# A change to a kernel

A Trainium2 kernel in Tile. Each change is traced through the code before it is run; then its result is given, and at the end why.

## The inputs

From the reference program:

~~~python
D_MODEL = 1024
BATCH = 1
SEQ = 512
DEPTH = 2
HEAD_DIM = 64
EPS = 1e-6
NEG_INF = -1e30
A_HEADS = 8
A_BRANCHES = ((128, 1), (512, 4), (2048, 16))
T5_BUCKETS = 32
T5_MAX_DIST = 1024
B_HEADS = 8
B_Q_RANK = 768
B_KV_RANK = 256
B_NOPE = 64
B_ROPE = 32
B_V = 64
ROPE_BASE = 10000.0
ATTN_BLOCK = 128
C_GROUPS = 8
C_GROUP_W = 64
C_CHUNK = 128
C_WIDTH = C_GROUPS * C_GROUP_W
D_HEADS = 8
GRID_W = 64
NA_ROWS = 8
NA_COLS = 16
FFN_HIDDEN = -(-8 * D_MODEL // (3 * 256)) * 256
A_WIDTH = A_HEADS * HEAD_DIM
D_WIDTH = D_HEADS * HEAD_DIM
EVEN_IN = 3 * A_WIDTH + B_Q_RANK + B_KV_RANK + B_ROPE
EVEN_MIX = A_WIDTH + B_HEADS * B_V
ODD_IN = 2 * C_WIDTH + 3 * D_WIDTH
ODD_MIX = C_WIDTH + D_WIDTH
N_EVEN = (DEPTH + 1) // 2
N_ODD = DEPTH // 2
DEPTH_2 = 1
HEAD_SIZE = 64
D_RWKV = D_MODEL
N_HEADS_RWKV = D_RWKV // HEAD_SIZE
DECAY_RANK = 64
AAA_RANK = 64
GATE_RANK = 128
VRES_RANK = 32
D_CONV = D_MODEL
CONV_WIDTH = 31
D_FF = 4 * D_MODEL
RMS_EPS = 1e-6
LN_EPS = 1e-5
DEPTH_3 = 1
def setup_inputs(seed=0):
    out = dict(first_inputs(seed))
    for name, value in second_inputs(seed + 1).items():
        if name != "x":
            out[name + "_2"] = value
    for name, value in third_inputs(seed + 2).items():
        if name != "x":
            out[name + "_3"] = value
    return out
def setup_inputs(seed=0):
    import zlib
    import numpy as np
    out = dict(_drawn_inputs(seed))
    spreads = {}
    factors = {'w_decay_up_2': 5.265,
     'k_k_2': 2.712,
     'gn_gain_2': 4.637,
     'gn_bias_2': 8.0,
     'conv_b_2': 8.0,
     'conv_ln_gain_2': 4.426,
     'conv_ln_bias_2': 8.0,
     'rel_bias_3': 6.65,
     'norm_mix_g_3': 3.576,
     'm_conv_w_3': 3.237,
     'm_conv_b_3': 200.0,
     'm_norm_g_3': 27.861,
     'da_lambda_3': 8.0,
     'da_norm_g_3': 25.915,
     'norm_ffn_g_3': 4.461,
     'ffn_conv_b_3': 4.79,
     'norm_ple_g_3': 200.0,
     'w_ple_gate_3': 28.744,
     'norm_final_g_3': 24.369,
     'p_3': 8.0,
     'w_ple_3': 8.0}
    for name, (base, spread) in spreads.items():
        noise = np.random.default_rng([zlib.crc32(name.encode()), seed]).standard_normal(out[name].shape)
        drawn = base * np.exp(spread * noise) if base else spread * noise
        out[name] = __import__('jax').numpy.asarray(drawn.astype(out[name].dtype))
    for name, factor in factors.items():
        out[name] = (out[name] * factor).astype(out[name].dtype)
    return out
~~~

## The kernel

This version passes the check below. Parts that the changes do not touch are left out, as marked.

~~~python
import math
from contextlib import ExitStack
import numpy as np
import concourse.bass as bass
import concourse.tile as tile
from concourse import mybir
F32 = mybir.dt.float32
F32R = mybir.dt.float32r
I32 = mybir.dt.int32
AF = mybir.ActivationFunctionType
ALU = mybir.AluOpType
AX = mybir.AxisListType
PSUM = bass.MemoryType.PSUM
T = 512
NB = 4
# ... lines 16 to 19 left out
class Prog:
    def __init__(self, tc, ctx, a, dbg=None):
# ... lines 22 to 28 left out
        self.sp = pool("small", bufs=2)
# ... lines 30 to 37 left out
        self.ones_r = self.cp.tile([128, 128], F32R, name="ones")
        nc.vector.tensor_scalar(out=self.ones_r, in0=self.ident, scalar1=0.0, scalar2=1.0, op0=ALU.mult, op1=ALU.add)
        self.ones = fr(self.ones_r)
# ... lines 41 to 50 left out
    def tmp(self, name, parts=128):
        return self.sp.tile([parts, T], F32, tag="tmp", name=name, bufs=3)
    def sq(self, name):
        return self.sp.tile([128, T], F32, tag="sq", name=name, bufs=2)
    def dump(self, name, ap_or_fn):
        if self.dbg is not None and name in self.dbg:
            ap_or_fn(self.dbg[name])
    def params(self, group, items):
# ... lines 59 to 62 left out
        stages = [self.tmp(f"parst_{group}{i}")[:, 0:128] for i in range(nt)]
# ... lines 64 to 83 left out
    def wsplit(self, n, width, loads, perm=None):
# ... lines 85 to 87 left out
        with self.tc.high_priority():
            raw = self.wp.tile([128, n, width], F32, tag="raw", name="raw")
            for dst, src in loads:
                nc.sync.dma_start(out=dst(raw), in_=src)
            for k in range(0, n, m):
                r = raw[:, k:min(n, k + m), :]
                hi = self.wp.tile([128, min(m, n - k), width], F32R, tag="whi", name="whi", bufs=4)
                lo = self.wp.tile([128, min(m, n - k), width], F32R, tag="wlo", name="wlo", bufs=4)
                parts.append((hi, lo))
# ... lines 97 to 102 left out
    def mm3(self, ps, whi, wlo, xhi, xlo, start, stop):
        nc = self.nc
        first = nc.tensor.matmul(ps, lhsT=whi, rhs=xhi, start=start, stop=False)
        nc.tensor.matmul(ps, lhsT=whi, rhs=xlo, start=False, stop=False)
        nc.tensor.matmul(ps, lhsT=wlo, rhs=xhi, start=False, stop=stop)
        return first
    def issue_after(self, ins, earlier):
        self.tc.add_manual_dep(ins.ins, earlier.ins.name,
                               mybir.DependencyInfo(mybir.DependencyClass.NoSync, mybir.DependencyReason.DATA),
                               reason="issue order")
    def queue_after_sum(self, ins, k):
        if self.norm_ins is not None and k == self.norm_k:
            self.issue_after(ins, self.norm_ins)
            self.norm_ins = None
    def slab(self, W, k0, n, ranges, perm=None):
        width = sum(w for _, w in ranges)
        loads, off = [], 0
        for c0, w in ranges:
            loads.append((lambda t, off=off, w=w: t[:, :, off:off + w],
# ... lines 122 to 124 left out
    def gemm_fm(self, W, kbase, act, groups, evac, perm=None):
        nk = len(act)
        for ranges, tiles in groups:
            pss = [self.pg.tile([128, T], F32, tag="g", name="psg") for _ in tiles]
            step = 2 * (T // sum(w for _, w in ranges)) if len(tiles) < 3 else 2
            for k0 in range(0, nk, step):
                n = min(step, nk - k0)
                w_of = self.slab(W, kbase + k0, n, ranges, perm)
                for mi, (_, off, w) in enumerate(tiles):
# ... lines 134 to 139 left out
            self.last_mm = i
            for mi, (tid, off, w) in enumerate(tiles):
# ... lines 142 to 162 left out
    def split(self, t, c, pool=None, tag="h", gain=None):
        nc = self.nc
        hi, lo = self.hbuf(c, pool, tag)
        if gain is None:
            nc.scalar.copy(hi, t)
            nc.vector.tensor_tensor(out=lo, in0=t, in1=fr(hi), op=ALU.subtract)
        else:
            nc.scalar.activation(out=hi, in_=t, func=AF.Copy, scale=gain)
            self.split_ins = nc.vector.scalar_tensor_tensor(out=lo, in0=t, scalar=gain, in1=fr(hi), op0=ALU.mult, op1=ALU.subtract)
        return hi, lo
    def sqadd(self, ss, t, c, scale=1.0):
        nc = self.nc
        if c == 0:
            nc.scalar.activation(out=ss, in_=t, func=AF.Square, scale=scale)
        else:
# ... lines 178 to 197 stand in the diff
        ps = self.ps("s", "ps_sum")
        for i, ss in enumerate(sss):
            for b in range(NB):
                first = i == 0 and b == 0
                self.sum_ins = nc.tensor.matmul(ps[:, 0:8] if first else ps[:, b * 2:b * 2 + 2],
                                                lhsT=ss[:, b * 128:(b + 1) * 128],
                                                rhs=self.one_z if first else self.ones[:, 0:2],
                                                start=first, stop=i == len(sss) - 1 and b == NB - 1)
                if after is not None:
# ... lines 207 to 223 left out
    def bcast(self, y, pool=None, tag="RSTD"):
        nc = self.nc
        yh = self.sp.tile([128, NB], F32R, tag="bc_h", name="bc_h")
        yl = self.sp.tile([128, NB], F32R, tag="bc_l", name="bc_l")
        nc.vector.tensor_copy(yh, y)
        nc.vector.tensor_tensor(out=yl, in0=y, in1=fr(yh), op=ALU.subtract)
        ps = self.ps("t", "ps_bc")
        for i, v in enumerate((yh, yl)):
            d = self.sp.tile([128, NB, 128], F32R, tag="sq", name="diag")
# ... lines 233 to 238 left out
    def rstd(self, ss, n, eps, bc=True, after=None):
        nc = self.nc
        s = self.colsum(ss, after)
        v = self.sp.tile([128, NB], F32, tag="rs_v", name="rs_v")
        nc.vector.tensor_scalar(out=v, in0=s, scalar1=1.0 / n, scalar2=eps, op0=ALU.mult, op1=ALU.add)
        y = self.rsqrt_col(v)
        return y, (self.bcast(y) if bc else None)
    def norm_in(self, gain):
# ... lines 247 to 253 stand in the diff
        return act, y, R
    def resid(self, tid, ps):
        self.nc.vector.tensor_tensor(out=self.x[tid], in0=self.x[tid], in1=ps, op=ALU.add)
    def load_x(self, src):
        nc = self.nc
        with self.tc.tile_pool(name="xload", bufs=1) as p:
# ... lines 260 to 271 left out
def fm_groups(c0, n, per=4, last=()):
    out, m = [], 0
    sizes = [per] * ((n - sum(last)) // per) + list(last)
    for k in sizes:
        out.append(([(c0 + m * 128, k * 128)], [(m + i, i * 128, 128) for i in range(k)]))
        m += k
    return out
class Block1:
# ... lines 280 to 283 left out
    def attend(self, scores, bias, vt, odd, po):
        nc = self.nc
        PT = self.app.tile([128, NB, T], F32, tag="PT", name="PT", bufs=2)
        for qb in range(NB):
# ... lines 288 to 292 left out
            if bias is not None:
                nc.vector.tensor_tensor_reduce(out=p, in0=ps, in1=bias(qb), scale=1.0, scalar=3.0e38,
                                               op0=ALU.add, op1=ALU.min, accum_out=mn)
                nc.scalar.activation(out=p, in_=p, func=AF.Exp, scale=-1.0, bias=mn, accum_out=den)
            else:
                nc.vector.tensor_reduce(out=mn, in_=ps, axis=AX.X, op=ALU.min)
                nc.scalar.activation(out=p, in_=ps, func=AF.Exp, scale=-1.0, bias=mn, accum_out=den)
# ... lines 300 to 302 left out
            else:
                nc.scalar.activation(out=p, in_=p, func=AF.Copy, scale=den)
# ... lines 305 to 315 left out
    def evac_v(self, v, y):
        nc = self.nc
        def f(b, ps, c0=0):
            nc.scalar.activation(out=v[:, b, c0:c0 + ps.shape[-1]], in_=ps, func=AF.Copy, scale=y[:, b:b + 1])
        return f
    def toeplitz_table(self, tab, onehot, add, nh, name):
# ... lines 322 to 326 left out
        for c in range(0, n, T):
            w = min(T, n - c)
            oh, ad, o = self.tmp("oh")[0:32, 0:w], self.tmp("ad")[0:nh, 0:w], self.tmp("o")[0:nh, 0:w]
# ... lines 330 to 348 left out
    def layer0(self):
        nc, a, tc = self.nc, self.a, self.tc
        with ExitStack() as st:
# ... lines 352 to 376 left out
            ssq = self.sp.tile([128, T], F32, tag="ss", name="ssq")
            sskv = self.sp.tile([128, T], F32, tag="ss", name="sskv")
            cq, kpe = {}, {}
            def ev_c(m, ps):
                if m == 8:
                    t = self.tmp("kpe")
# ... lines 383 to 385 left out
                t = self.tmp("cq")
# ... lines 387 to 394 left out
            gr.append(([(2560, 32)], [(8, 0, 32)]))
# ... lines 396 to 414 left out
            def ev_uq(tid, ps):
# ... lines 416 to 422 left out
                sh = self.tmp("rsh")
                nc.scalar.copy(sh, ps)
                t = self.tmp("rt")
                nc.vector.tensor_tensor(out=t, in0=ps, in1=CR, op=ALU.mult)
                sw = self.tmp("rsw")
# ... lines 428 to 474 left out
            self.gemm_fm(a["ev_w_out"][0], 4, [mix[4 + i] for i in range(4)], fm_groups(0, 8, last=LAST), self.resid)
    def rope(self, t, C, S):
        nc = self.nc
        sw = self.tmp("kswap")[64:96, :]
# ... lines 479 to 484 left out
    def ffn_swiglu(self, layer, extra=None):
# ... lines 486 to 488 left out
        with self.tc.tile_pool(name="ffn", bufs=1) as fp:
            if extra is not None:
                extra = extra(fp)
            for c0, n in ((0, 12), (12, 10)):
                hid = {}
                part = {}
                def ev(tid, ps):
# ... lines 496 to 498 left out
                    if kind == "g":
                        nc.scalar.activation(out=t, in_=t, func=AF.Silu)
                        part[c] = t
                        if extra is not None and c % 4 == 0:
# ... lines 503 to 507 left out
                for c in range(0, n, 2):
                    f = (c0 + c) * 128
                    groups.append(([(f, 256), (2816 + f, 256)],
                                   [(("g", c), 0, 128), (("g", c + 1), 128, 128), (("u", c), 256, 128), (("u", c + 1), 384, 128)]))
                self.gemm_fm(Wgu, 0, act, groups, ev)
                self.gemm_fm(Wd, c0, [hid[c] for c in range(n)], fm_groups(0, 8, last=LAST if c0 else ()), self.resid)
    def layer1(self):
        nc, a, tc = self.nc, self.a, self.tc
        with tc.tile_pool(name="rpb", bufs=1) as p:
# ... lines 517 to 525 left out
        with ExitStack() as st:
# ... lines 527 to 546 left out
            def ev_vs(b, ps):
                nc.scalar.activation(out=v[:, b, :], in_=ps, func=AF.Gelu_apprx_tanh, scale=y[:, b:b + 1])
# ... lines 549 to 577 left out
            Rn = self.tmp("Rn")
# ... lines 579 to 585 left out
            def ev_u(m, ps):
                t = self.tmp("nu")
# ... lines 588 to 593 left out
            for m in range(4):
# ... lines 595 to 600 left out
                t = self.tmp("sg")
# ... lines 602 to 610 left out
            for h in range(8):
# ... lines 612 to 623 left out
                for cb, s0 in enumerate((0, 8, 24, 32)):
# ... lines 625 to 630 left out
                    nc.vector.tensor_tensor_reduce(out=p, in0=ps[:, 0:256], in1=B[:, (cb + 1) // 2 if cb < 3 else 2].rearrange("p a m -> p (a m)"),
                                                   scale=1.0, scalar=3.0e38, op0=ALU.add, op1=ALU.min, accum_out=mn)
                    nc.scalar.activation(out=p, in_=p, func=AF.Exp, scale=-1.0, bias=mn, accum_out=den)
# ... lines 634 to 636 left out
                    else:
                        nc.scalar.activation(out=p, in_=p, func=AF.Copy, scale=den)
# ... lines 639 to 656 left out
            self.gemm_fm(a["od_w_out"][0], 4, [mix[4 + i] for i in range(4)], fm_groups(0, 8, last=LAST), self.resid)
class Block2:
# ... lines 659 to 682 left out
    def modulated(self, R, A, sh):
        nc = self.nc
        act = []
        for c in range(8):
            t = self.tmp("h")
            hi, lo = self.hbuf(c)
            nc.vector.scalar_tensor_tensor(out=t, in0=self.x[c], scalar=A[:, c:c + 1], in1=R, op0=ALU.mult, op1=ALU.mult)
            nc.scalar.activation(out=hi, in_=t, func=AF.Identity, bias=sh[:, c:c + 1])
            self.split_ins = nc.vector.scalar_tensor_tensor(out=lo, in0=t, scalar=sh[:, c:c + 1], in1=fr(hi),
                                                            op0=ALU.add, op1=ALU.subtract)
            act.append((hi, lo))
# ... lines 694 to 716 stand in the diff
        v2 = self.sp.tile([128, NB], F32, tag="rs_v", name="rs_v2")
        nc.vector.tensor_scalar(out=v2, in0=v[:, :, 1], scalar1=-eps1, scalar2=None, op0=ALU.add)
        nc.vector.scalar_tensor_tensor(out=v2, in0=v[:, :, 0], scalar=eps2, in1=v2, op0=ALU.mult, op1=ALU.add)
        def y1(after):
            w = self.sp.tile([128, NB], F32, tag="rs_v", name="rs_v1")
            self.issue_after(nc.vector.tensor_copy(w, v[:, :, 0]), after)
            return self.rsqrt_col(w)
        return self.rsqrt_col(v2), y1
    def block2(self, R12, y1):
# ... lines 726 to 728 left out
        y_d = tc.dram_tile([8, 128, T], F32, name="dram_y")
        glo_d = tc.dram_tile([128, T], F32, name="dram_glo")
        g_d = tc.dram_tile([16, 128, T], F32, name="dram_gates")
# ... lines 732 to 736 left out
        with ExitStack() as st:
            self.psum_phase(st, {"p": 2, "st": 1, "y": 1}, {"s": "p", "t": "p", "i": "y"})
            R1 = self.bcast(y1(self.split_ins))
            for c in range(8):
                nc.vector.scalar_tensor_tensor(out=self.x[c], in0=self.x[c], scalar=self.col("final_gain", c), in1=R1,
                                               op0=ALU.mult, op1=ALU.mult)
                nc.sync.dma_start(out=x_d[c], in_=self.x[c])
            self.dump("x1", lambda d: [nc.sync.dma_start(out=d[i], in_=self.x[i]) for i in range(8)])
# ... lines 745 to 751 stand in the diff
            self.nka = rp.tile([128, 8], F32, name="nka")
            nc.vector.tensor_scalar(out=self.nka, in0=self.col("k_a_2", 0, 8), scalar1=-1.0, scalar2=None, op0=ALU.mult)
            def ev_low(m, ps):
                xs = self.shift(ps, 24 + m, self.tmp("xs_low"))
                if m == 0:
                    tw = rp.tile([128, T], F32, tag="tw", name="tw")
                    alo = rp.tile([128, T], F32, tag="alo", name="alo")
                    nc.scalar.activation(out=tw[0:64, :], in_=xs[0:64, :], func=AF.Tanh)
                    nc.gpsimd.memset(tw[64:128, :], 0.0)
                    nc.gpsimd.memset(tw[64:65, :], 1.0)
                    nc.gpsimd.memset(alo[0:64, :], 0.0)
                    nc.scalar.copy(alo[64:128, :], xs[64:128, :])
                    low["w"], low["a"] = tw, alo
# ... lines 765 to 781 left out
            self.zK = [rp.tile([128, 8, 128], F32, tag=f"zK{i}", name=f"zK{i}") for i in range(2)]
            for t in self.zV + self.zD + self.zK:
# ... lines 784 to 786 left out
            def wide_out(ks, last=()):
                gm = self.mod[:, 16:24]
                def res(tid, ps):
                    x = self.x[tid]
                    if last:
# ... lines 792 to 794 left out
                self.gemm_fm(a["w_out_2"][0], ks[0], [actm[k] for k in ks], fm_groups(0, 8, last=last), res)
            def y_buf(c):
                if c < 2:
                    if c == 0:
                        low["y"] = rp.tile([128, 4, T], F32R, tag="MLR", name="ya01", bufs=2)
                    return low["y"][:, 2 * c, :], low["y"][:, 2 * c + 1, :]
                if c < 5:
                    t = rp.tile([128, 2, T], F32R, tag=("ar", "KB", "VU")[c - 2], name="ya", bufs=2)
                    return t[:, 0, :], t[:, 1, :]
                tag, n = ("rot", 6) if c < 7 else ("ct", 2)
                return [rp.tile([128, T], F32R, tag=tag, name="ya", bufs=n) for _ in range(2)]
            def y_glo():
                gl = rp.tile([128, T], F32, tag="glu", name="glow", bufs=3)
                nc.sync.dma_start(out=gl, in_=glo_d)
# ... lines 809 to 827 stand in the diff
                    hi, lo = y_buf(c)
                    nc.scalar.copy(hi, gt)
                    nc.vector.tensor_tensor(out=lo, in0=gt, in1=fr(hi), op=ALU.subtract)
                    actm[c] = (hi, lo)
            def reload_x():
                for c in range(8):
                    if c < 4:
                        if c % 2 == 0:
                            xt = rp.tile([128, 2, T], F32, tag=f"zK{c // 2}", name="xt")
                        self.x[c] = xt[:, c % 2, :]
                    else:
                        self.x[c] = rp.tile([128, T], F32, tag=("tw", "alo", "E", "kE")[c - 4], name="xt")
# ... lines 840 to 843 left out
            def filler(f):
                with tc.high_priority(offset=self.fill_offset):
                    if f[0] == "c":
                        self.conv_tiles(W, act, int(f[1]), int(f[2]), z)
                    elif f[0] == "g":
                        self.gate_tiles(W, act, int(f[1]), int(f[2]), g_d)
                    elif f[0] == "m":
                        for c in range(int(f[1]), int(f[1]) + int(f[2])):
                            gt = self.tmp("gz")
                            nc.sync.dma_start(out=gt, in_=g_d[8 + c])
                            nc.gpsimd.tensor_tensor(out=z[c], in0=z[c], in1=gt, op=ALU.mult)
                    elif f[0] == "h":
# ... lines 856 to 868 stand in the diff
            self.rwkv_invert(P)
            for f in order[0].split():
                filler(f)
            for p in range(8):
                low["y7"] = self.rwkv_steps(P, y_d)
                if p < 7:
                    P = self.rwkv_prep(W, act, p + 1, low)
                    self.rwkv_invert(P)
                for f in order[p + 1].split():
# ... lines 878 to 880 left out
    def shift(self, ps, mcol, out):
        nc = self.nc
        pp = self.rp.tile([128, T + 1], F32, tag="pp", name="pp", bufs=1)
        nc.gpsimd.memset(pp[:, 0:1], 0.0)
        nc.scalar.activation(out=pp[:, 1:T + 1], in_=ps, func=AF.Copy, scale=self.col("mu_shift_2", mcol))
        nc.vector.scalar_tensor_tensor(out=out, in0=ps, scalar=self.mu1[:, mcol:mcol + 1], in1=pp[:, 0:T],
# ... lines 887 to 889 left out
        return self.rp.tile([128, T], F32, tag="rot", name=name, bufs=6)
# ... lines 891 to 893 left out
    def rwkv_prep(self, W, act, p, low):
        nc, a, tc, rp = self.nc, self.a, self.tc, self.rp
# ... lines 896 to 906 left out
        ps = self.psp("ps_w")
        for b in range(NB):
            nc.tensor.matmul(ps[:, b * 128:(b + 1) * 128], lhsT=low["w"][:, b * 128:(b + 1) * 128], rhs=WD,
# ... lines 910 to 912 left out
        ps = self.psp("ps_a")
        nc.tensor.matmul(ps, lhsT=WA, rhs=low["a"], start=True, stop=True)
        at = self.rot("a")
        nc.scalar.activation(out=at, in_=ps, func=AF.Sigmoid, bias=self.col("a0_2", p))
        ps = self.psp("ps_cum")
# ... lines 918 to 920 left out
        E = rp.tile([128, 8, 65], F32, tag="E", name="E")
        nc.gpsimd.memset(E[:, :, 0:1], 1.0)
        nc.scalar.activation(out=E[:, :, 1:65], in_=c8(ps), func=AF.Exp)
        Ei = self.rot("Ei")
        nc.scalar.activation(out=Ei, in_=ps, func=AF.Exp, scale=-1.0)
        GC = rp.tile([128, 8], F32, tag="GC", name="GC", bufs=2)
        nc.vector.tensor_copy(GC, E[:, :, 64])
# ... lines 928 to 933 left out
        nc.scalar.activation(out=kk, in_=k, func=AF.Copy, scale=self.col("k_k_2", p))
        sq = self.rp.tile([128, T], F32, tag="ct", name="kksq", bufs=2)
        nc.scalar.activation(out=sq, in_=k, func=AF.Square, scale=self.col("k_k_2", p))
        ps = self.psp("ps_kn")
        for b in range(NB):
            nc.tensor.matmul(ps[:, b * 2:b * 2 + 2], lhsT=sq[:, b * 128:(b + 1) * 128], rhs=self.bones[:, 0:128:64],
# ... lines 940 to 945 left out
        nc.scalar.activation(out=t, in_=at, func=AF.Identity, scale=self.col("k_a_2", p), bias=self.nka[:, p:p + 1])
        nc.vector.scalar_tensor_tensor(out=k, in0=t, scalar=1.0, in1=k, op0=ALU.add, op1=ALU.mult)
        nc.scalar.copy(c8(sq), y8.unsqueeze(2).to_broadcast([128, 8, 64]))
        ps = self.psp("ps_kt")
        for b in range(NB):
            nc.tensor.transpose(ps[:, b * 128:(b + 1) * 128], sq[:, b * 128:(b + 1) * 128], self.ident)
        nc.vector.tensor_tensor(out=kk, in0=kk, in1=ps, op=ALU.mult)
        ar = rp.tile([128, 8, 2, 64], F32, tag="ar", name="ar", bufs=2)
        nc.vector.scalar_tensor_tensor(out=ar[:, :, 0, :], in0=c8(kk), scalar=-1.0, in1=E[:, :, 0:64],
                                       op0=ALU.mult, op1=ALU.mult)
        nc.vector.tensor_tensor(out=ar[:, :, 1, :], in0=c8(r), in1=E[:, :, 1:65], op=ALU.mult)
        nc.gpsimd.tensor_tensor(out=kk, in0=kk, in1=at, op=ALU.mult)
        kE = rp.tile([128, 8, 128], F32, tag="kE", name="kE")
        nc.vector.tensor_tensor(out=kE[:, :, 0:64], in0=c8(k), in1=c8(Ei), op=ALU.mult)
        nc.vector.tensor_tensor(out=kE[:, :, 64:128], in0=c8(kk), in1=c8(Ei), op=ALU.mult)
        MLR = rp.tile([128, 2, 8, 2, 64], F32, tag="MLR", name="MLR", bufs=2)
        ML, MR = MLR[:, :, :, 0, :], MLR[:, :, :, 1, :]
        for e in range(2):
            es = slice(64 * e, 64 * e + 64)
            kz = self.zK[e]
            nc.scalar.copy(kz[es], kE[es])
# ... lines 967 to 977 left out
        nc.gpsimd.tensor_tensor(out=kE, in0=kE, in1=GC.unsqueeze(2).to_broadcast([128, 8, 128]), op=ALU.mult)
        KB = rp.tile([128, 8, 128], F32, tag="KB", name="KB", bufs=2)
        for c0 in (0, 4):
            ps = self.psp("ps_kb")
            for c in range(4):
                nc.tensor.transpose(ps[:, c * 128:(c + 1) * 128], kE[:, c0 + c, :], self.ident)
# ... lines 984 to 986 left out
        for c0 in (0, 4):
# ... lines 988 to 992 left out
        ps = self.psp("ps_bon")
        nc.tensor.matmul(ps, lhsT=self.bones, rhs=t, start=True, stop=True)
        bon = self.sp.tile([128, T], F32, tag="RSTD", name="bon", bufs=2) if p % 3 == 2 else self.rp.tile([128, T], F32, tag="bon", name="bon", bufs=2)
# ... lines 996 to 999 left out
    def rwkv_invert(self, P):
        nc, tc, rp, p = self.nc, self.tc, self.rp, P["p"]
        L = rp.tile([128, 32, 32], F32, tag="uL", name="uL")
# ... lines 1003 to 1010 left out
        tm = rp.tile([128, 576], F32, tag="uT", name="uT")
# ... lines 1012 to 1053 left out
        ps = self.ps("i", "ps_D")
# ... lines 1055 to 1058 left out
        ps = self.ps("i", "ps_T")
# ... lines 1060 to 1066 left out
        ps = self.ps("i", "ps_X")
# ... lines 1068 to 1075 left out
    def rwkv_steps(self, P, y_d):
        nc, rp, p = self.nc, self.rp, P["p"]
# ... lines 1078 to 1114 left out
        sq = rp.tile([128, 64], F32, tag="ysq", name="ysq")
        for i in range(8):
            nc.scalar.activation(out=sq, in_=yv[:, i], func=AF.Square, bias=m8[:, i:i + 1], accum_out=v8[:, i:i + 1])
# ... lines 1118 to 1120 left out
        for i in range(8):
            nc.scalar.activation(out=yv[:, i], in_=yv[:, i], func=AF.Identity, scale=rs[:, i:i + 1], bias=m8[:, i:i + 1])
        ps = self.ps("y", "ps_yt")
# ... lines 1124 to 1128 left out
        if p < 7:
            nc.sync.dma_start(out=y_d[p], in_=y2)
        return y2
    def conv_tiles(self, W, act, c, n, z):
        nc, rp = self.nc, self.rp
        sg = {}
        def ev(tid, ps):
# ... lines 1136 to 1144 left out
            nc.scalar.activation(out=z[i], in_=g[:, 0:T], func=AF.Identity, scale=cw(0), bias=self.col("conv_b_2", i))
# ... lines 1146 to 1150 left out
            if i == 0:
                self.zsum = self.sp.tile([128, T], F32, tag="ss", name="zs")
            elif i == 1:
# ... lines 1154 to 1161 left out
    def gate_tiles(self, W, act, g, n, g_d, z=None):
        nc = self.nc
        def ev(m, ps):
            t = self.tmp("gs")
            nc.scalar.activation(out=t, in_=ps, func=AF.Sigmoid)
            if z is None:
                nc.sync.dma_start(out=g_d[g + m], in_=t)
# ... lines 1169 to 1172 left out
    def conv_mean(self, z):
        nc = self.nc
        m = self.sp.tile([128, NB], F32, tag="rs_v", name="zm")
        nc.vector.tensor_scalar(out=m, in0=self.colsum(self.zsum, self.last_mm), scalar1=1.0 / 1024, scalar2=None, op0=ALU.mult)
        M = self.bcast(m)
        self.zsum = self.sp.tile([128, T], F32, tag="ss", name="zss")
# ... lines 1179 to 1181 left out
    def conv_norm(self, z):
        nc = self.nc
        _, R = self.rstd(self.zsum, 1024, 1e-5, after=self.last_mm)
        for c in range(8):
            nc.vector.tensor_tensor(out=z[c], in0=z[c], in1=R, op=ALU.mult)
            nc.scalar.activation(out=z[c], in_=z[c], func=AF.Silu, scale=self.col("conv_ln_gain_2", c),
                                 bias=self.col("conv_ln_bias_2", c))
        self.dump("yb", lambda d: [nc.sync.dma_start(out=d[i], in_=z[i]) for i in range(8)])
    def ffn_relu2(self):
        nc, a = self.nc, self.a
        y, R = self.rstd(self.sumsq(self.x), 1024, 1e-6)
# ... lines 1193 to 1200 left out
        with self.tc.tile_pool(name="ffn2", bufs=1) as fp:
            for c0, n in ((0, 12), (12, 12), (24, 8)):
# ... lines 1203 to 1209 left out
                self.gemm_fm(a["w_ff_out_2"][0], c0, [hid[c] for c in range(n)], fm_groups(0, 8, last=LAST if c0 == 24 else ()), res)
class Block3:
    def lam(self):
        nc, a = self.nc, self.a
        lv = self.tmp("lv")[:, 0:256].rearrange("p (a b) -> p a b", a=4)
        nc.scalar.dma_start(out=lv.rearrange("p a b -> p (a b)"),
                            in_=a["da_lambda_3"].rearrange("o a b -> o (a b)").to_broadcast([128, 256]))
        pr = self.tmp("lvp")[:, 0:128].rearrange("p (a b) -> p a b", a=2)
# ... lines 1218 to 1225 left out
    def conv_taps(self, ps, R, name, wcol, bcol, taps, out, bufs=2):
        nc = self.nc
        pp = self.qp.tile([128, T + taps - 1], F32, tag=name, name=name, bufs=bufs)
        nc.gpsimd.memset(pp[:, 0:taps - 1], 0.0)
        nc.vector.tensor_tensor(out=pp[:, taps - 1:], in0=ps, in1=R, op=ALU.mult)
        nc.scalar.activation(out=out, in_=pp[:, 0:T], func=AF.Identity, scale=wcol(0), bias=bcol)
        for j in range(1, taps):
            nc.vector.scalar_tensor_tensor(out=out, in0=pp[:, j:j + T], scalar=wcol(j), in1=out, op0=ALU.mult, op1=ALU.add)
    def block3_mix(self):
        nc, a, tc = self.nc, self.a, self.tc
        W = a["w_in_3"][0]
        g_d = tc.dram_tile([16, 128, T], F32, name="dram_gates3")
# ... lines 1238 to 1249 left out
        with ExitStack() as st:
# ... lines 1251 to 1261 left out
            gt = {}
            def ev_if(m, ps):
                t = self.tmp("mif")
# ... lines 1265 to 1273 left out
                gt["if"] = ift
# ... lines 1275 to 1282 left out
            def ev_mv(b, ps):
                nc.scalar.activation(out=mv[:, b, :, 0:128], in_=ps.rearrange("p (h d) -> p h d", h=4), func=AF.Copy,
                                     scale=y12[:, b:b + 1])
# ... lines 1286 to 1292 left out
            def ev_g(m, ps):
                t = self.tmp("gs3")
                nc.vector.tensor_tensor(out=t, in0=ps, in1=R12, op=ALU.mult)
                nc.scalar.activation(out=t, in_=t, func=AF.Sigmoid)
                nc.gpsimd.dma_start(out=g_d[m], in_=t)
# ... lines 1298 to 1300 left out
            self.mlstm_gates(gt)
# ... lines 1302 to 1309 left out
            for i, f in enumerate(["q", "k", "v", "0", "1 2", "3", "", ""]):
                if i < 4:
                    hms.append(self.mlstm_head(i, gt, qk, mv, mo))
                else:
                    hds.append(self.diff_head(i - 4, tabD, qz, kt, dv, nlam))
# ... lines 1315 to 1321 left out
        with tc.tile_pool(name="b3m", bufs=1) as mp:
            mixed = {}
            hold = {}
            def ev_br(tid, ps):
                k, c = tid
                g = mp.tile([128, T], F32, tag="g" + k, name="g" + k, bufs=3)
                nc.sync.dma_start(out=g, in_=g_d[c + (8 if k == "b" else 0)])
# ... lines 1329 to 1339 left out
            self.gemm_fm(a["w_out_3"][0], 0, [mixed[c] for c in range(8)], fm_groups(0, 8, last=LAST), self.resid)
    def mlstm_gates(self, gt):
        nc, a, ap = self.nc, self.a, self.ap
        ift = gt["if"]
# ... lines 1344 to 1347 left out
        nc.scalar.activation(out=t, in_=t, func=AF.Exp, scale=-1.0)
# ... lines 1349 to 1354 left out
        gt["causal"] = causal
        ps = self.ps("s", "ps_cs")
        lf2 = lf.rearrange("p b h -> p (b h)")
        nc.tensor.matmul(ps[:, 0:16], lhsT=triu, rhs=lf2, start=True, stop=True)
        nc.tensor.matmul(ps[:, 16:32], lhsT=self.ones, rhs=lf2, start=True, stop=True)
# ... lines 1360 to 1369 left out
        for h in range(4):
            XB = self.bcast(x[:, :, h], ap, "XB")
            for i in range(NB):
                w = 128 * (i + 1)
                j = self.sq("cm")
# ... lines 1375 to 1385 left out
        nc.scalar.activation(out=em, in_=em, func=AF.Exp, scale=-1.0)
        gt.update(x=x, mx=mx, em=em)
    def mlstm_head(self, h, gt, qk, mv, mo):
        nc, ap = self.nc, self.ap
        MB = self.bcast(gt["mx"][:, :, h], ap, "XB")
        ws = []
        for j in range(NB):
            w = T - 128 * j
            D = ap.tile([128, T], F32, tag="P", name="mD", bufs=6)
            nc.vector.tensor_tensor(out=D[:, 0:128], in0=MB[:, 128 * j:128 * j + 128], in1=gt["causal"][:, 1, :], op=ALU.add)
            nc.scalar.activation(out=D[:, 0:128], in_=D[:, 0:128], func=AF.Exp, scale=-1.0, bias=gt["x"][:, j, h:h + 1])
            if j < NB - 1:
                nc.scalar.activation(out=D[:, 128:w], in_=MB[:, 128 * (j + 1):], func=AF.Exp, scale=-1.0, bias=gt["x"][:, j, h:h + 1])
# ... lines 1399 to 1401 left out
            ws.append(D)
        o = self.ap.tile([128, T], F32, tag="ho", name="hm_tm", bufs=2)
        pt = self.ps("o", "ps_hmt")
        for i in range(NB):
# ... lines 1406 to 1412 left out
            nc.vector.tensor_tensor(out=c[:, 0:1], in0=c[:, 0:1], in1=gt["em"][:, i, h:h + 1], op=ALU.max)
# ... lines 1414 to 1420 left out
    def head_norm(self, ov, c):
        nc = self.nc
        sq = self.sq("hsq")[:, 0:128]
        nc.scalar.activation(out=sq, in_=ov, func=AF.Square, accum_out=c[:, 1:2])
# ... lines 1425 to 1427 left out
    def diff_head(self, h, tab, qz, kt, dv, nlam):
# ... lines 1429 to 1436 left out
        for i in range(NB):
            w = 128 * (i + 1)
            pr = []
            for e in range(2):
# ... lines 1441 to 1445 left out
                nc.vector.tensor_tensor_reduce(out=p[:, 0:w], in0=ps[:, 0:w], in1=Th[:, 384 - 128 * i:512], scale=1.0, scalar=3.0e38,
                                               op0=ALU.add, op1=ALU.min, accum_out=mn)
                nc.scalar.activation(out=p[:, 0:w], in_=p[:, 0:w], func=AF.Exp, scale=-1.0, bias=mn, accum_out=den)
# ... lines 1449 to 1451 left out
                pr.append((p, den))
# ... lines 1453 to 1472 left out
    def ffn_conv(self):
        nc, a = self.nc, self.a
        act, y, R = self.norm_in(("norm_ffn_g_3", 0))
        with self.tc.tile_pool(name="ffn3", bufs=1) as fp:
            self.qp = fp
            for c0, n in ((0, 12), (12, 10)):
# ... lines 1479 to 1492 left out
                for c in range(0, n, 2):
                    f = (c0 + c) * 128
                    groups.append(([(2816 + f, 256), (f, 256)],
                                   [(("g", c), 0, 128), (("g", c + 1), 128, 128), (("u", c), 256, 128), (("u", c + 1), 384, 128)]))
                self.gemm_fm(a["w_up_3"][0], 0, act, groups, ev)
                self.gemm_fm(a["w_down_3"][0], c0, [hid[c] for c in range(n)], fm_groups(0, 8, last=LAST if c0 else ()), self.resid)
    def ple_in(self, pp):
        nc, a = self.nc, self.a
        pt = pp.tile([128, NB, 256], F32, name="p3")
        nc.scalar.dma_start(out=pt, in_=a["p_3"][0, 0].rearrange("(b p) d -> p b d", p=128))
        pact = []
        for c in range(2):
# ... lines 1505 to 1507 left out
            t = self.tmp("pT")
            nc.vector.tensor_copy(t, ps)
            pact.append(self.split(t, c, pp, "p"))
        return pact
    def ple(self, pp, pact):
        nc, a = self.nc, self.a
        pl = [pp.tile([128, T], F32, name=f"pl{c}") for c in range(8)]
# ... lines 1515 to 1518 left out
        def ev_g(m, ps):
            t = self.tmp("pg")
# ... lines 1521 to 1524 left out
        self.gemm_fm(a["w_ple_gate_3"][0], 0, act, fm_groups(0, 8, last=LAST), ev_g)
    def finish(self, dst):
        nc = self.nc
        with self.tc.tile_pool(name="fin", bufs=1) as fp:
            xg, tr = [], {}
            for c in range(8):
                t = fp.tile([128, T], F32, name=f"xg{c}")
                nc.scalar.activation(out=t, in_=self.x[c], func=AF.Copy, scale=self.col("norm_final_g_3", c))
                xg.append(t)
            y, _ = self.rstd(self.sumsq(self.x), 1024, 1e-6, bc=False)
# ... lines 1535 to 1541 left out
            for c0 in (0, 4):
                for b in range(NB):
                    s = slice(c0 * 128, c0 * 128 + T)
                    if b % 2:
                        nc.scalar.activation(out=o[b][:, s], in_=tr[b, c0], func=AF.Copy, scale=y[:, b:b + 1])
# ... lines 1547 to 1549 left out
def constants():
# ... lines 1551 to 1585 left out
    k["k_bones"] = np.kron(np.eye(2), np.ones((64, 64))).astype(np.float32)
# ... lines 1587 to 1617 left out
class Net(Prog, Block1, Block2, Block3):
    def par(self, group, names):
        items = []
        for n in names:
# ... lines 1622 to 1625 left out
            elif k == 3:
                ap = ap.rearrange("a b c -> (a b c)")
            items.append((n, ap, int(np.prod(ap.shape)) // 128))
        self.params(group, items)
    def run(self, out):
# ... lines 1631 to 1643 left out
        with ExitStack() as st:
# ... lines 1645 to 1648 left out
            pp = st.enter_context(self.tc.tile_pool(name="ple", bufs=1))
            pact = self.ple_in(pp)
# ... lines 1651 to 1669 left out
~~~

## The check

Each version is built for the chip and then run in the instruction-level simulator with its race detector on. The run must end, and the outputs must be finite and agree with the reference within bounds. A version can fail by a data race, a semaphore race, a deadlock, NaN or inf, wrong values, a read of memory that it has not written, or a refusal by the build. The simulator fills memory that was never written with NaN and refuses most reads of bytes that still belong to an earlier tile. Tile gives a tile its slot at its first write; tiles of one tag take their slots in the order in which the code first writes them, while other ready work may be reordered; a deadlock over slots is found when the kernel is built.

## Change 1, to the kernel above

~~~diff
--- before.py
+++ after.py
@@ -178,20 +178,20 @@
             sq = self.sq("sq")
             nc.scalar.activation(out=sq, in_=t, func=AF.Square, scale=scale)
             (nc.gpsimd if c < 4 else nc.vector).tensor_tensor(out=ss, in0=ss, in1=sq, op=ALU.add)
-    def sumsq(self, tiles, scale=None, before=None):
+    def sumsq(self, tiles, scale=None, before=None, ends=1):
         ss = self.sp.tile([128, T], F32, tag="ss", name="ss")
-        last = self.sp.tile([128, T], F32, tag="RSTD", name="sql", bufs=2)
+        last = self.sp.tile([128, T], F32, tag="RSTD", name="sql", bufs=2) if ends else None
         n = len(tiles)
         for c in range(n):
             if before is not None:
                 before(c)
         for c, t in enumerate(tiles):
             sc = scale(c) if scale else 1.0
-            if c < n - 1:
+            if c < n - ends:
                 self.sqadd(ss, t, c, scale=sc)
             else:
                 self.nc.scalar.activation(out=last, in_=t, func=AF.Square, scale=sc)
-        return [ss, last]
+        return [ss, last][:1 + ends]
     def colsum(self, sss, after=None):
         nc = self.nc
         sss = sss if isinstance(sss, list) else [sss]
@@ -247,7 +247,7 @@
         act = {}
         def before(c):
             act[c] = self.split(self.x[c], c, gain=self.col(gain[0], gain[1] + c))
-        ss = self.sumsq(self.x, before=before)
+        ss = self.sumsq(self.x, before=before, ends=0)
         act = [act[c] for c in range(8)]
         y, R = self.rstd(ss, 1024, 1e-6)
         self.norm_ins = self.sum_ins
@@ -694,23 +694,31 @@
         return act
     def double_norm(self, gain, eps1, eps2):
         nc = self.nc
-        gq = self.sp.tile([128, 8, 2], F32, tag="gq", name="gq", bufs=1)
-        nc.vector.tensor_copy(gq[:, :, 0], self.ones[:, 0:8])
+        g2 = self.sp.tile([128, 8], F32, tag="gq", name="g2", bufs=1)
         g = self.col(gain, 0, 8)
-        nc.vector.tensor_tensor(out=gq[:, :, 1], in0=g, in1=g, op=ALU.mult)
-        gq0 = self.sp.tile([128, 8], F32, tag="gq0", name="gq0", bufs=1)
-        nc.vector.memset(gq0, 0.0)
-        nc.vector.tensor_copy(gq0[:, 0:2], gq[:, 0, :])
+        nc.vector.tensor_tensor(out=g2, in0=g, in1=g, op=ALU.mult)
+        e = self.sp.tile([128, 12], F32, tag="gq0", name="sel", bufs=1)
+        nc.vector.memset(e, 0.0)
+        nc.vector.memset(e[:, 1:2], 1.0)
+        nc.vector.memset(e[:, 10:11], 1.0)
+        nc.vector.tensor_copy(e[:, 11:12], g2[:, 7:8])
         ps = self.ps("s", "ps_sum2")
+        s1 = self.sp.tile([128, T], F32, tag="ss", name="s1")
+        s2 = self.sp.tile([128, T], F32, tag="ss", name="s2")
         with self.tc.high_priority():
             for c in range(8):
-                sq = self.tmp("sqn")
+                sq = s1 if c == 0 else self.tmp("sqn")
                 nc.scalar.activation(out=sq, in_=self.x[c], func=AF.Square)
+                if c == 0:
+                    nc.vector.tensor_scalar(out=s2, in0=s1, scalar1=g2[:, 0:1], scalar2=None, op0=ALU.mult)
+                elif c < 7:
+                    nc.vector.tensor_tensor(out=s1, in0=s1, in1=sq, op=ALU.add)
+                    nc.vector.scalar_tensor_tensor(out=s2, in0=sq, scalar=g2[:, c:c + 1], in1=s2, op0=ALU.mult, op1=ALU.add)
+            for t, r in ((s1, e[:, 1:3]), (s2, e[:, 0:2]), (sq, e[:, 10:12])):
                 for b in range(NB):
-                    first = c == 0 and b == 0
-                    nc.tensor.matmul(ps[:, 0:8] if first else ps[:, b * 2:b * 2 + 2],
-                                     lhsT=sq[:, b * 128:(b + 1) * 128], rhs=gq0 if first else gq[:, c, :],
-                                     start=first, stop=c == 7 and b == NB - 1)
+                    first = t is s1 and b == 0
+                    nc.tensor.matmul(ps[:, 0:8] if first else ps[:, b * 2:b * 2 + 2], lhsT=t[:, b * 128:(b + 1) * 128],
+                                     rhs=e[:, 1:9] if first else r, start=first, stop=t is sq and b == NB - 1)
         sums = ps[:, 0:8].rearrange("p (b c) -> p b c", c=2)
         v = self.sp.tile([128, NB, 2], F32, tag="rs_v2", name="rs_v2", bufs=1)
         nc.vector.tensor_scalar(out=v, in0=sums, scalar1=1.0 / 1024, scalar2=eps1, op0=ALU.mult, op1=ALU.add)
@@ -745,7 +753,7 @@
             rst = ExitStack()
             rp = rst.enter_context(tc.tile_pool(name="rwkv", bufs=1))
             self.rp = rp
-            low = {}
+            low = {"yl": []}
             self.mu1 = rp.tile([128, 26], F32, name="mu1")
             nc.vector.tensor_scalar(out=self.mu1, in0=self.col("mu_shift_2", 0, 26), scalar1=-1.0, scalar2=1.0,
                                     op0=ALU.mult, op1=ALU.add)
@@ -809,19 +817,34 @@
                 low["glo"] = [rp.tile([128, T], F32R, tag="glu", name="glo", bufs=3) for _ in range(2)]
                 nc.scalar.copy(low["glo"][0], gl)
                 nc.vector.tensor_tensor(out=low["glo"][1], in0=gl, in1=fr(low["glo"][0]), op=ALU.subtract)
+            def y_load(c):
+                if c == 0:
+                    low["zK"] = [rp.tile([128, 2, T], F32, tag=f"zK{i}", name="yl") for i in range(2)]
+                if c == 4:
+                    low["uL"] = rp.tile([128, 2, T], F32, tag="uL", name="yl")
+                if c < 4:
+                    gt, tag = low["zK"][c // 2][:, c % 2, :], ("tw", "alo", "E", "kE")[c]
+                elif c < 6:
+                    gt, tag = low["uL"][:, c % 2, :], ("pp", "uT")[c - 4]
+                else:
+                    gt, tag = self.tmp("gt"), None
+                nc.sync.dma_start(out=gt, in_=g_d[c])
+                yt = low["y7"]
+                if c < 7:
+                    yt = rp.tile([128, T], F32, tag=tag, name="yl") if tag else self.tmp("yt")
+                    nc.sync.dma_start(out=yt, in_=y_d[c])
+                return gt, yt
             def y_gate(c0, n):
                 glo = low["glo"]
+                yl = low["yl"]
+                if c0 == 7:
+                    yl.append(y_load(7))
                 w_of = self.slab(a["w_gate_up_2"][0], 0, 1, [(c0 * 128, n * 128)])
                 for c in range(c0, c0 + n):
                     ps = self.pg.tile([128, T], F32, tag="g", name="psg")
                     s = slice((c - c0) * 128, (c - c0 + 1) * 128)
                     self.mm3(ps, *[w[:, s] for w in w_of(0)], glo[0], glo[1], True, True)
-                    gt = self.tmp("gt")
-                    nc.sync.dma_start(out=gt, in_=g_d[c])
-                    yt = low["y7"]
-                    if c < 7:
-                        yt = self.tmp("yt")
-                        nc.sync.dma_start(out=yt, in_=y_d[c])
+                    gt, yt = yl[c]
                     nc.vector.scalar_tensor_tensor(out=gt, in0=yt, scalar=self.col("gn_bias_2", c), in1=gt,
                                                    op0=ALU.add, op1=ALU.mult)
                     nc.vector.tensor_tensor(out=gt, in0=gt, in1=ps, op=ALU.mult)
@@ -856,13 +879,13 @@
                         self.gate_tiles(W, act, 8 + int(f[1]), int(f[2]), g_d)
                     elif f[0] == "z":
                         self.gate_tiles(W, act, 8 + int(f[1]), int(f[2]), None, z)
-                    elif f[0] == "l":
-                        self.last_mm = None
+                    elif f[0] == "y" and len(f) == 3:
+                        y_gate(int(f[1]), int(f[2]))
                     else:
                         {"n": lambda: self.conv_mean(z), "n2": lambda: self.conv_norm(z), "x": reload_x, "s": split_z, "w": lambda: wide_out(range(8, 16), LAST),
-                         "ya": lambda: (y_glo(), y_gate(0, 4)), "yb": lambda: y_gate(4, 3),
+                         "p": lambda: (y_glo(), [low["yl"].append(y_load(c)) for c in range(4)]), "q": lambda: [low["yl"].append(y_load(c)) for c in range(4, 6)], "r": lambda: low["yl"].append(y_load(6)),
                          "y7": lambda: (y_gate(7, 1), wide_out([7])), "yw": lambda: wide_out(range(7))}[f]()
-            order = ["c01", "c12 g01", "c31 g11", "c41", "c51 g22", "c62 g42", "g61 h01", "g71 n h12 h32 h53 x ya n2 m08 yb s", "yw y7 w"]
+            order = ["c01", "c12", "c31 g02", "c42", "g22", "c62 g42", "g61 h01", "g71 n h12 h33 h62 p y04 n2 q r y43 m08 s", "x yw y7 w"]
             self.lo_on = "vpp"
             self.n_psp = 0
             P = self.rwkv_prep(W, act, 0, low)
~~~

### Trace

1. Inventory, in diff order.
   - `sumsq` gains `ends`. With 0 there is no `last` tile (tag `RSTD`), and the result is `[ss]`.
   - `norm_in` passes `ends=0`.
   - `double_norm` has `g2` (tag `gq`), `e` [128,12] (tag `gq0`), `s1` and `s2` (tag `ss`), and 12 matmuls in place of 32.
   - `low` starts with a list `yl`.
   - `y_load` is new, on tags `zK0`, `zK1`, `tw`, `alo`, `E`, `kE`, `uL`, `pp`, `uT` and `tmp`. `y_gate` takes its operands from `yl`.
   - The dispatcher drops `l`, `ya` and `yb`, and adds `y` with two digits, `p`, `q` and `r`. `order` is rearranged and `x` moves to the last entry.

2. `sumsq` with `ends=0` and n=8. The test `c < n - ends` is c < 8, so c=0 writes `ss` by Square, c=1..3 add on GpSimd and c=4..7 add on VectorE. The `else` that would write `last=None` is never taken. `[ss, None][:1]` is `[ss]`. In `colsum`, `len(sss)` is 1, so `first` falls at i=0, b=0 and `stop` at i=0, b=3. With the default `ends=1` the slice is `[:2]` and the split at n-1 is as before. GpSimd touches only `ss` and `sq`, both in SBUF.

3. Can the missing `RSTD` tile or the extra `sq` tile block a slot? One `RSTD` tile fewer is claimed. The eighth term takes one more `sq` tile (2 slots), freed by its add. `ss` is released after four sum matmuls that wait on nothing from the gemm, so the NoSync edge behind `self.norm_ins` points to an instruction that can always be reached.

4. `double_norm` columns. After the memset and writes, `e` is 0 except e[1]=1, e[10]=1 and e[11]=g2[7]. Thus `e[:, 1:3]`=(1,0), `e[:, 0:2]`=(0,1), `e[:, 10:12]`=(1,g2[7]) and `e[:, 1:9]`=(1,0,...,0), eight wide. Every column read is covered by `nc.vector.memset(e, 0.0)`.

5. `double_norm` sums. At c=0, `sq` is `s1`=x0² and `s2`=g2[0]·x0². At c=1..6, `s1` gains x² and `s2` gains g2[c]·x². At c=7, `sq` is a `tmp` tile, neither branch runs, and this square goes straight into the last four matmuls. Column 2b receives s1+sq, the plain sum over 8 tiles; column 2b+1 receives s2+g2[7]·sq. The in-place adds at c=1 come after the read of `s1` into `s2` in code, so Tile orders them.

6. Is the accumulation group sound? The first matmul has `start=True` and writes `ps[:, 0:8]`, setting the bits of all eight columns. The Trainium skill's PSUM page says later matmuls without the first flag add where the bit is set. For b=1 of `s1`, columns 2:4 hold 0 and gain (sum,0). The `s2` and `sq` passes add to the same pairs. `t is s1` and `t is sq` name different tiles since at c=7 `sq` is no longer `s1`. The values match the old ones up to fp32 order, and the last product has `stop`.

7. Slots there: `self.sp = pool("small", bufs=2)` gives `ss` two slots, and `s1` and `s2` are first written in the order of their creation. Each middle `sqn` (3 slots) is freed by its two VectorE reads. `gq` shrinks, and `gq0` grows by 16 bytes. The scalars `g2[:, c:c + 1]` are legal [P,1] operands.

8. Coverage of `order`, nine entries for index 0 and p+1=1..8. Conv: c01, c12, c31, c42, c62 give 0, 1-2, 3, 4-5, 6-7. Gates: g02, g22, g42, g61, g71 give 0..7. Second gates: h01, h12, h33, h62 give 8, 9-10, 11-13, 14-15. All of `g_d` is written, and indices 8..15 precede `m08`. `n` follows the conv tiles, `n2` comes before `m08`, and `s` follows `m08`.

9. Dispatch. "y04" and "y43" have length 3 and become `y_gate(0, 4)` and `y_gate(4, 3)`. "yw" and "y7" have length 2 and reach the dictionary, as do p, q, r, x, s, n, n2 and w. No entry uses `l`, `ya` or `yb`.

10. Indices into `yl`. `p` appends 0..3, `q` 4 and 5, `r` 6. `y04` reads 0..3 and `y43` reads 4..6. In the last entry `y_gate(7, 1)` first appends index 7, then reads it. At c=7, `low["y7"]` already comes from `rwkv_steps` of p=7, since order[8] follows it. For c<7 `y_d[c]` is written: order[7] runs after steps(6), which stores `y_d[6]`. `g_d[0..6]` precede as well.

11. Shapes. The `zK` tile [128,2,T] is 1024 floats, equal to [128,8,128]. `uL` is 1024 floats against 32·32. `pp` is 512 against 513, `uT` 512 against 576, `E` 512 against 520, `kE` 512 against 1024. No tag grows. c=0,1 use halves 0 and 1 of `zK0`, c=2,3 those of `zK1`, c=4,5 those of `uL`: no half is reused.

12. Do the borrowed tags still hold data that steps(7) needs? `zK0`, `zK1`, `tw`, `alo`, `E` and `kE` were claimed by `reload_x` at this same point in the earlier order. `pp` is printed in `shift`; prep of p=7 is already issued. `uL` and `uT` are written in `rwkv_invert` of p=7; whether steps reads them stands in left-out lines. If it did, Tile would hold the new load until that read. The late load feeds only `y43`, which steps(7) does not consume, so the printed lines form no cycle.

13. Could `reload_x` meet held slots? It now claims `zK0`, `zK1`, `tw`, `alo`, `E` and `kE` after their `yl` tiles. Those are last read in `y_gate(0, 4)`, which stands earlier in code and needs nothing from `x`. `self.x` is reassigned before `yw`, the first filler that adds to it. The printed fillers in between use `act`, `z` and the DRAM tiles.

14. `tmp` pressure: `r` takes two of three slots (`gt`, `yt` for c=6), held until `y43` reads them. The printed part of `y_gate` takes no further `tmp`, and `m08` with its `gz` tiles comes later with the third slot. `y7` takes one. `y_buf` claims `MLR`, `ar`, `KB`, `VU` and `rot` in the same phase as before, with the same amounts.

15. Forecast. The riskiest new access is the load into `uL`, `pp` and `uT` before steps(7). Tile's release dependency closes it, because the claimed tiles stand later in each tag's code order and feed only the gate. The rebuilt PSUM group gives the old sums. No fault is found, and the residual doubt lies in the left-out invert and steps lines.

Verdict before the run: it passes the check (chance of passing: 87 in 100).

### Result

The version passed the check.

## Why change 1 passed

A near version deadlocked:

~~~text
DeadlockException: Deadlock detected!
Tile yl_16804 (needed by I-16805, InstDMACopy from kernel.py::827) is waiting for a slot of tag 'tw' of pool 'rwkv' (bufs=1); all of that tag's slots are held by xt_16787.
Tile yl_16807 (needed by I-16808, InstDMACopy from kernel.py::827) is waiting for a slot of tag 'alo' of pool 'rwkv' (bufs=1); all of that tag's slots are held by xt_16789.
Tile yl_16810 (needed by I-16811, InstDMACopy from kernel.py::827) is waiting for a slot of tag 'E' of pool 'rwkv' (bufs=1); all of that tag's slots are held by xt_16791.
[cut]
~~~

From that version to this one (the hunks that bear on the fault; 4 others are left out):

~~~diff
--- before.py
+++ after.py
@@ -746,5 +754,5 @@
             rp = rst.enter_context(tc.tile_pool(name="rwkv", bufs=1))
             self.rp = rp
-            low = {}
+            low = {"yl": []}
             self.mu1 = rp.tile([128, 26], F32, name="mu1")
             nc.vector.tensor_scalar(out=self.mu1, in0=self.col("mu_shift_2", 0, 26), scalar1=-1.0, scalar2=1.0,
@@ -829,5 +837,7 @@
             def y_gate(c0, n):
                 glo = low["glo"]
-                yl = {c: y_load(c) for c in range(c0, c0 + n)}
+                yl = low["yl"]
+                if c0 == 7:
+                    yl.append(y_load(7))
                 w_of = self.slab(a["w_gate_up_2"][0], 0, 1, [(c0 * 128, n * 128)])
                 for c in range(c0, c0 + n):
@@ -870,11 +880,11 @@
                     elif f[0] == "z":
                         self.gate_tiles(W, act, 8 + int(f[1]), int(f[2]), None, z)
-                    elif f[0] == "l":
-                        self.last_mm = None
+                    elif f[0] == "y" and len(f) == 3:
+                        y_gate(int(f[1]), int(f[2]))
                     else:
                         {"n": lambda: self.conv_mean(z), "n2": lambda: self.conv_norm(z), "x": reload_x, "s": split_z, "w": lambda: wide_out(range(8, 16), LAST),
-                         "ya": lambda: (y_glo(), y_gate(0, 4)), "yb": lambda: y_gate(4, 3),
+                         "p": lambda: (y_glo(), [low["yl"].append(y_load(c)) for c in range(4)]), "q": lambda: [low["yl"].append(y_load(c)) for c in range(4, 6)], "r": lambda: low["yl"].append(y_load(6)),
                          "y7": lambda: (y_gate(7, 1), wide_out([7])), "yw": lambda: wide_out(range(7))}[f]()
-            order = ["c01", "c12", "c31 g02", "c42", "g22", "c62 g42", "g61 h01", "g71 n h12 h33 h62 x ya yb n2 m08 s", "yw y7 w"]
+            order = ["c01", "c12", "c31 g02", "c42", "g22", "c62 g42", "g61 h01", "g71 n h12 h33 h62 p y04 n2 q r y43 m08 s", "x yw y7 w"]
             self.lo_on = "vpp"
             self.n_psp = 0
~~~

It could most easily have broken in the tags that `y_load` shares with `reload_x`: `zK0`, `zK1`, `tw`, `alo`, `E` and `kE`. The pool is opened with `bufs=1`, so each of those tags has one slot.

The near version's order has "x ya yb". There `reload_x` wrote its `xt` tiles first, and `y_load`, called inside `y_gate`, then asked for the same tags. An `xt` tile is `self.x[c]`, still needed by the later `wide_out` fillers. Those need `actm`, which `y_gate` fills only after its `yl` loads. Each side waits for the other. The message says this for `tw`, `alo` and `E`: each `yl` tile waits for a slot "held by xt_…". The rest is cut, so the same for `kE` and the `zK` tags is likely.

The passing version's order is "… p y04 n2 q r y43 m08 s", "x yw y7 w". The four borrowed `yl` pairs are written at `p` and last read in `y_gate(0, 4)`, so their slots free before `reload_x` claims them at `x`. `y7` comes after `x`, but `y_load(7)` takes only a `tmp` tile and `low["y7"]`. `self.x` is first used again at `yw`, after `x`. The deciding rule, first writes of one tag in code order, comes from the check text; the message shows the holders.

On a chip. No chip run of this version is shown, and a pass in the simulator leaves that open.

The trace in hindsight. The forecast was right. Step 13 decided it: the `yl` tiles are claimed first, are last read in `y_gate(0, 4)`, and need nothing from `x`. Recounted: 12 matmuls against 32, `gq0` 16 bytes larger, `E` 520 and `uT` 576 floats, nine `order` entries, gates 0..7 and 8..15 all written. Step 15 ranked the `uL`, `pp` and `uT` loads as riskiest, while the near run broke on tags shared with `xt`, which step 13 had closed. Step 12 rested on left-out lines of `rwkv_invert` and `rwkv_steps`; the pass settles that these loads neither deadlock nor spoil the result in the simulator. It also bears out the `tmp` slot count in step 14 and the regrouped sums of steps 4 to 6 there.

To carry over. When loads are moved early into borrowed single-slot tags, list every other claimer of each tag in code order, and check that each earlier holder's last reader does not depend on the new load. Here the position of `reload_x` relative to `y_load` decides between a pass and a slot deadlock.
